# A change to a kernel

A Trainium2 kernel in Tile for eight cores. Each change is traced through the code before it is run; then its result is given, and at the end why.

## The inputs

From the reference program:

~~~python
D_MODEL = 1024
BATCH = 1
SEQ = 1024
DEPTH = 1
GRID_W = 64
WIN_R = 8
WIN_C = 16
NA_HEADS = 8
NA_HEAD_DIM = D_MODEL // 16
NA_WIDTH = NA_HEADS * NA_HEAD_DIM
GLA_HEADS = 4
GLA_DK = D_MODEL // 16
GLA_DV = D_MODEL // 8
GLA_KEY_WIDTH = GLA_HEADS * GLA_DK
GLA_VAL_WIDTH = GLA_HEADS * GLA_DV
GLA_RANK = 16
GLA_TAU = 16.0
HGRN_HEADS = 4
HGRN_DK = 128
HGRN_DV = D_MODEL // 8
HGRN_KEY_WIDTH = HGRN_HEADS * HGRN_DK
HGRN_VAL_WIDTH = HGRN_HEADS * HGRN_DV
CHUNK = 16
N_BRANCHES = 3
PROJ_SIZES = (NA_WIDTH, NA_WIDTH, NA_WIDTH,
              GLA_KEY_WIDTH, GLA_KEY_WIDTH, GLA_VAL_WIDTH, GLA_VAL_WIDTH, 2 * GLA_RANK,
              HGRN_KEY_WIDTH, 2 * HGRN_KEY_WIDTH, HGRN_VAL_WIDTH, HGRN_VAL_WIDTH,
              N_BRANCHES * D_MODEL)
PROJ_WIDTH = sum(PROJ_SIZES)
FFN_HIDDEN = ((8 * D_MODEL // 3 + 255) // 256) * 256
N_MOD = 6
RMS_EPS = 1e-6
NEG_INF = -1e30
F_FLOOR = 1e-30
kernel_name = 'hybrid_na_gla_hgrn2_encoder'
_drawn_inputs = setup_float32
def setup_float32(seed: int = 0) -> dict:
    key = jax.random.key(0)
    ks = jax.random.split(key, 24)
    nrm = lambda k, shape, scale: jax.random.normal(k, shape, jnp.float32) * scale
    return {
        'x': nrm(ks[0], (BATCH, SEQ, D_MODEL), 1.0),
        'c': nrm(ks[1], (BATCH, D_MODEL), 1.0),
        'w_ada': nrm(ks[2], (DEPTH, D_MODEL, N_MOD * D_MODEL), D_MODEL ** -0.5),
        'b_ada': nrm(ks[3], (DEPTH, N_MOD * D_MODEL), 0.02),
        'norm1_w': 1.0 + nrm(ks[4], (DEPTH, D_MODEL), 0.02),
        'w_in': nrm(ks[5], (DEPTH, D_MODEL, PROJ_WIDTH), D_MODEL ** -0.5),
        'na_rpb': nrm(ks[6], (DEPTH, NA_HEADS, 2 * WIN_R - 1, 2 * WIN_C - 1), 0.1),
        'gla_lr_up': nrm(ks[7], (DEPTH, 2, GLA_RANK, GLA_KEY_WIDTH), GLA_RANK ** -0.5),
        'gla_lr_bias': nrm(ks[8], (DEPTH, 2, GLA_KEY_WIDTH), 0.02),
        'gla_norm_w': 1.0 + nrm(ks[9], (DEPTH, GLA_DV), 0.02),
        'hgrn_lb_logits': nrm(ks[10], (DEPTH, 2 * HGRN_KEY_WIDTH), 1.0),
        'hgrn_norm_w': 1.0 + nrm(ks[11], (DEPTH, HGRN_DV), 0.02),
        'w_proj_na': nrm(ks[12], (DEPTH, NA_WIDTH, D_MODEL), NA_WIDTH ** -0.5),
        'w_proj_gla': nrm(ks[13], (DEPTH, GLA_VAL_WIDTH, D_MODEL), GLA_VAL_WIDTH ** -0.5),
        'w_proj_hgrn': nrm(ks[14], (DEPTH, HGRN_VAL_WIDTH, D_MODEL), HGRN_VAL_WIDTH ** -0.5),
        'w_out': nrm(ks[15], (DEPTH, D_MODEL, D_MODEL), D_MODEL ** -0.5),
        'norm2_w': 1.0 + nrm(ks[16], (DEPTH, D_MODEL), 0.02),
        'w_ffn_gate': nrm(ks[17], (DEPTH, D_MODEL, FFN_HIDDEN), D_MODEL ** -0.5),
        'w_ffn_up': nrm(ks[18], (DEPTH, D_MODEL, FFN_HIDDEN), D_MODEL ** -0.5),
        'w_ffn_down': nrm(ks[19], (DEPTH, FFN_HIDDEN, D_MODEL), FFN_HIDDEN ** -0.5),
        'final_norm_w': 1.0 + nrm(ks[20], (D_MODEL,), 0.02),
    }
def setup_float32(seed=0):
    import zlib
    import numpy as np
    out = dict(_drawn_inputs(seed))
    spreads = {}
    factors = {'norm1_w': 4.489,
     'na_rpb': 79.175,
     'gla_lr_bias': 22.076,
     'gla_norm_w': 25.45,
     'hgrn_norm_w': 26.31,
     'norm2_w': 17.354,
     'final_norm_w': 24.605}
    for name, (base, spread) in spreads.items():
        noise = np.random.default_rng([zlib.crc32(name.encode()), seed]).standard_normal(out[name].shape)
        drawn = base * np.exp(spread * noise) if base else spread * noise
        out[name] = __import__('jax').numpy.asarray(drawn.astype(out[name].dtype))
    for name, factor in factors.items():
        out[name] = (out[name] * factor).astype(out[name].dtype)
    return out
def setup_inputs():
    return {k: jnp.asarray(v).astype(jnp.bfloat16) for k, v in setup_float32(0).items()}
~~~

## The kernel

This version passes the check below. Parts that the changes do not touch are left out, as marked.

~~~python
import numpy as np
import ml_dtypes
import concourse.bass as bass
from concourse import libnrt, mybir
from concourse.kernels.custom_comms.mesh import (
    tile_mesh_allgather_device,
    tile_mesh_alltoall_device,
)
BF = mybir.dt.bfloat16
F32 = mybir.dt.float32
U8 = mybir.dt.uint8
AF = mybir.ActivationFunctionType
OP = mybir.AluOpType
AX = mybir.AxisListType
CORES = ("core_a", "core_b", "hbm")
ALL = [list(range(8))]
D = 1024
FH = 2816
def input_shard_spec():
    return {
        "na_rpb": (None, CORES, None, None),
    }
def _consts():
# ... lines 24 to 26 left out
    for d in range(2):
        cc = c if d == 0 else 63 - c
        cs = np.clip(cc - 8, 0, 48)
        for base, n, d0 in ((0, 896, -3), (896, 640, -2)):
            j = np.arange(n)
            delta, rk, kc = j // 128 + d0, (j % 128) // 64, j % 64
            kcc = kc if d == 0 else 63 - kc
            ok = (kcc[None] >= cs[:, None]) & (kcc[None] < cs[:, None] + 16)
            if base:
                diff = 2 * delta[None] + rk[None] - rq[:, None]
                lo, hi = (-4, 3) if d == 0 else (-3, 4)
                ok &= (diff >= lo) & (diff <= hi)
            dm[d, :, base : base + n] = np.where(ok, 3.0e38, -1e30)
# ... lines 40 to 44 left out
    lm = np.zeros((128, 6, 32), np.uint8)
    jj, ii = (p % 32)[:, None], np.arange(32)[None]
    lm[:, 0] = jj == ii
    for n in range(5):
# ... lines 49 to 52 left out
    b = ml_dtypes.bfloat16
    return (
        dm.astype(b),
        np.concatenate([eye, rev, f64], 1).astype(b),
        perm.astype(b),
        lm.reshape(128, 192),
        eye,
    )
def kernel(tc, ins, outs):
    nc = tc.nc
    V, S, G, T, SP = nc.vector, nc.scalar, nc.gpsimd, nc.tensor, nc.sync
    out = outs[0]
    dm, ij, perm, lm, eyef = _consts()
    dm_d = nc.inline_tensor(dm, name="c_dm")
    ij_d = nc.inline_tensor(ij, name="c_ij")
    perm_d = nc.inline_tensor(perm, name="c_perm")
    lm_d = nc.inline_tensor(lm, name="c_lm")
    eye_d = nc.inline_tensor(eyef, name="c_eye")
    mod_g = nc.dram_tensor("mod_g", [4096], F32)
    rp_d = nc.dram_tensor("rp_d", [640], BF)
    pid = nc.partition_id()
    rev = pid // 4
    h4 = pid % 4
    w_in = ins["w_in"][0]
    wv = w_in.rearrange("(k p) n -> p k n", p=128)
    from contextlib import ExitStack
    es = ExitStack()
    with es:
        cst = es.enter_context(tc.sbuf_pool(name="cst", bufs=1))
        pp = es.enter_context(tc.psum_pool(name="pp", bufs=1))
        def bank(dt=F32, n=512):
            return pp.tile([128, n], dt, tag="a", bufs=4, name="ps_a")
        def bank2():
            return pp.tile([128, 1024], F32, tag="s2", bufs=2, name="ps_s2")
        NB = 13
        wpool = es.enter_context(tc.sbuf_pool(name="wst", bufs=NB))
        cnt = {"alloc": 0, "rel": 0}
        def slot_tile():
            assert cnt["alloc"] - NB < cnt["rel"], "slot still in use"
            cnt["alloc"] += 1
            return wpool.tile([128, 4096], BF, tag="w", name="w")
        half = cst.tile([128, 16], F32, name="half")
        G.memset(half[:], -0.5)
        dmy = cst.tile([128, 1], F32, name="dmy")
        G.memset(dmy[:], 1.0)
        early = es.enter_context(ExitStack())
        ep = early.enter_context(tc.sbuf_pool(name="early", bufs=1, side="right"))
        wa = slot_tile()[:, 0:2048].rearrange("p (k n) -> p k n", k=8)
        xr = [slot_tile()[:].rearrange("p (t n) -> p t n", t=4) for _ in range(2)]
        xT = [slot_tile()[:].rearrange("p (k n) -> p k n", k=8) for _ in range(2)]
        wfA = slot_tile()[:].rearrange("p (k n) -> p k n", k=8)
        wfB = slot_tile()[:, 0 : 8 * 336].rearrange("p (k n) -> p k n", k=8)
        wa2 = slot_tile()[:].rearrange("p (k n) -> p k n", k=8)
        wav = ins["w_ada"][0].rearrange("(k p) n -> p k n", p=128)
        man = tc.manual_schedule()
        man.__enter__()
        c8 = ep.tile([8, 128], BF, name="c8")
        SP.dma_start(out=c8[:], in_=ins["c"][0].rearrange("(k p) -> k p", p=128))
        for i in range(2):
            (S if i else SP).dma_start(
                out=wa[:, 4 * i : 4 * i + 4, :], in_=wav[:, 4 * i : 4 * i + 4, bass.ds(pid * 256, 256)]
            )
        idj = cst.tile([128, 384], BF, name="idj")
        G.dma_start(out=idj[:], in_=ij_d[:, :])
        I, J, F64 = idj[:, 0:128], idj[:, 128:256], idj[:, 256:384]
        ba = ep.tile([1, 256], BF, name="ba")
        G.dma_start(out=ba[:], in_=ins["b_ada"][:, bass.ds(pid * 256, 256)])
        eyeF = cst.tile([128, 128], F32, name="eyeF")
        eye8 = eyeF[0:8, 0:8]
        G.dma_start(out=eyeF[:], in_=eye_d[:, :])
        pm = cst.tile([128, 128], BF, name="pm")
        G.dma_start(out=pm[:], in_=perm_d[bass.ds(rev, 1), :, :].rearrange("o p n -> p (o n)"))
        nst = cst.tile([16, 128], BF, name="nst")
        G.dma_start(out=nst[0:8, :], in_=ins["norm1_w"][0].rearrange("(k p) -> k p", p=128))
        G.dma_start(out=nst[8:16, :], in_=ins["norm2_w"][0].rearrange("(k p) -> k p", p=128))
        rp = ep.tile([1, 2, 640], BF, name="rp")
# ... lines 129 to 132 left out
        def load_x(t):
            row = rev * (7 - 2 * t) + t
            return SP.dma_start(out=xr[t // 4][:, t % 4, :], in_=x[bass.ds(row * 128, 128), :])
        for t in range(8):
            load_x(t)
        th = ep.tile([8, 128], F32, name="th")
        ca8 = ep.tile([8, 128], BF, name="ca8")
        S.activation(out=th[:], in_=c8[:], func=AF.Sigmoid)
        V.tensor_tensor(out=ca8[:], in0=th[:], in1=c8[:], op=OP.mult)
        psb = bank(BF, 1024)
        T.transpose(out=psb[:, 0:8], in_=ca8[:], identity=idj[0:8, 0:8])
        ca = cst.tile([128, 8], BF, name="ca")
        V.tensor_copy(out=ca[:], in_=psb[:, 0:8])
        ml = ep.tile([1, 256], F32, name="ml")
        ps0 = bank()
        for k in range(8):
            T.matmul(ps0[0:1, 0:256], lhsT=ca[:, k : k + 1], rhs=wa[:, k, :], start=k == 0, stop=k == 7)
        cnt["rel"] = 1
        gate = V.tensor_tensor(out=ml[:], in0=ps0[0:1, 0:256], in1=ba[:], op=OP.add)
        mrow = ep.tile([8, 256], F32, name="mrow")
        tile_mesh_allgather_device(tc, mrow[:], ml[:], "R p f -> S (R p) f", replica_groups=ALL)
        def after(inst, dep):
            tc.add_manual_dep(
                inst.ins, dep.ins.name,
                mybir.DependencyInfo(mybir.DependencyClass.Sync, mybir.DependencyReason.DATA),
                reason="bulk loads stay behind the modulation exchange",
            )
# ... lines 160 to 171 left out
        xo = cst.tile([128, D], BF, name="xo")
# ... lines 173 to 178 left out
        ssq = ep.tile([128, 16], F32, name="ssq")
        rst = ep.tile([128, 16], F32, name="rst")
        def rstd(dst, src, n, eps=1e-6):
            G.tensor_scalar(out=src, in0=src, scalar1=1.0 / n, scalar2=eps, op0=OP.mult, op1=OP.add)
            G.tensor_tensor(out=dst, in0=src, in1=half[:, 0 : src.shape[1]], op=OP.pow)
        junk = ep.tile([128, D], BF, name="junk")
        xoT = ep.tile([128, 8, 128], BF, name="xoT")
        junk2 = xoT[:].rearrange("p k n -> p (k n)")
        def sumsq(eng, src, col):
            if eng is S:
                S.activation(out=junk[:], in_=src, func=AF.Square, accum_out=ssq[:, col : col + 1])
            else:
                V.scalar_tensor_tensor(
                    out=junk2, in0=src, scalar=1.0, in1=src, op0=OP.mult, op1=OP.mult,
                    accum_out=ssq[:, col : col + 1],
                )
        xoT = ep.tile([128, 8, 128], BF, name="xoT")
        def dgm(col, pmat):
            dg = ep.tile([128, 128], BF, name="dg", bufs=4)
            V.tensor_scalar_mul(out=dg[:], in0=pmat, scalar1=rst[:, col : col + 1])
            return dg
        def tmm(src, dg):
            pss = []
            for g in range(2):
                ps = bank() if g else bank2()
                for kk in range(4):
                    k = g * 4 + kk
                    T.matmul(
                        ps[:, kk * 128 : kk * 128 + 128],
                        lhsT=src[:, k * 128 : k * 128 + 128], rhs=dg[:], start=True, stop=True,
                    )
                pss.append(ps)
            return pss
        def evac(pss, col, dst):
            for g in range(2):
                i = pss[g][:, 0:512].rearrange("p (k n) -> p k n", k=4)
                if g == 0 or col % 4 == 3:
                    S.copy(out=dst(g), in_=i)
                else:
                    V.tensor_copy(out=dst(g), in_=i)
        def xsrc(t):
            return xo[:] if t == 8 else xr[t // 4][:, t % 4, :]
        def stats(*grp):
            for t in grp:
                sumsq(S if t % 2 else V, xsrc(t), t)
            rstd(rst[:, grp[0] : grp[-1] + 1], ssq[:, grp[0] : grp[-1] + 1], D)
        def xdst(t):
            return lambda g: xT[t // 4][:, g * 4 : g * 4 + 4, (t % 4) * 128 : (t % 4) * 128 + 128]
        hT = xT
        def modulate(hf):
            for k in range(8):
                if k % 8 in (3, 6, 7):
                    S.activation(out=hT[hf][:, k, :], in_=xT[hf][:, k, :], func=AF.Identity,
                                 scale=A1[:, k : k + 1], bias=ab[:, k : k + 1])
                else:
                    V.tensor_scalar(out=hT[hf][:, k, :], in0=xT[hf][:, k, :], scalar1=A1[:, k : k + 1],
                                    scalar2=ab[:, k : k + 1], op0=OP.mult, op1=OP.add)
        rfl = rp[:, 0, 64:529]
        rfa = rfl.ap
# ... lines 238 to 253 left out
        lmk = cst.tile([128, 192], U8, name="lmk")
        G.dma_start(out=lmk[:], in_=lm_d[:, :])
        lru = cst.tile([16, 64], BF, name="lru")
# ... lines 257 to 262 left out
        lrb16 = cst.tile([128, 1], BF, name="lrb16")
# ... lines 264 to 271 left out
        nwb = cst.tile([128, 256], BF, name="nwb")
        G.dma_start(out=nwb[:, 0:128], in_=ins["gla_norm_w"][0:1, :].partition_broadcast(128))
        G.dma_start(out=nwb[:, 128:256], in_=ins["hgrn_norm_w"][0:1, :].partition_broadcast(128))
        ab = cst.tile([128, 48], F32, name="ab")
        nwc = cst.tile([128, 16], F32, name="nwc")
        A1 = cst.tile([128, 8], F32, name="A1")
        A2 = cst.tile([128, 8], F32, name="A2")
        psb = bank(BF, 1024)
        T.transpose(out=psb[:, 0:16], in_=nst[:], identity=idj[0:16, 0:16])
        V.tensor_copy(out=nwc[:], in_=psb[:, 0:16])
        ps = bank()
        for j in range(2):
            T.transpose(out=ps[:, j * 8 : j * 8 + 8], in_=mrow[:, j * 128 : j * 128 + 128], identity=eye8)
        V.tensor_copy(out=ab[:, 0:16].rearrange("p (r j) -> p j r", j=2),
                      in_=ps[:, 0:16].rearrange("p (j r) -> p j r", j=2))
        V.scalar_tensor_tensor(out=A1[:], in0=ab[:, 8:16], scalar=1.0, in1=nwc[:, 0:8], op0=OP.add, op1=OP.mult)
# ... lines 288 to 295 left out
        Gt = cst.tile([128, D], BF, name="Gt")
        braw = Gt[:, 0:896]
        msk = cst.tile([128, 1536], BF, name="msk")
# ... lines 299 to 311 left out
        hoT = cst.tile([128, 8, 128], BF, name="hoT")
        def own():
            evac(tmm(xo[:], d8), 8, lambda g: xoT[:, g * 4 : g * 4 + 4, :])
            for k in range(8):
                G.tensor_scalar(out=hoT[:, k, :], in0=xoT[:, k, :], scalar1=A1[:, k : k + 1],
                                scalar2=ab[:, k : k + 1], op0=OP.mult, op1=OP.add)
# ... lines 318 to 322 left out
        for c0 in [5664 + 512 * j for j in range(5)] + [2560, 5152, 8224]:
# ... lines 324 to 332 left out
        for j0 in range(0, 22, 4):
            nj = min(4, 22 - j0)
            specs.append((dv[:, j0 : j0 + nj, :], nj, D))
        wts = []
        def pump():
            while len(wts) < len(specs) and cnt["alloc"] - NB < cnt["rel"]:
                src, k, n = specs[len(wts)]
                t = slot_tile()[:, 0 : k * n].rearrange("p (k n) -> p k n", k=k)
                SP.dma_start(out=t, in_=src)
                wts.append(t)
        def release(n=1):
            cnt["rel"] += n
            pump()
        lin = es.enter_context(ExitStack())
        lp = lin.enter_context(tc.sbuf_pool(name="lin", bufs=1, reuse_waits="tile"))
        W = (1024, 512)
        qr = [lp.tile([128, W[b]], BF, name=f"qr{b}") for b in range(2)]
        qP = [lp.tile([128, W[b]], BF, name=f"qP{b}") for b in range(2)]
        kS = [lp.tile([128, W[b]], BF, name=f"kS{b}") for b in range(2)]
        Tl = [{1 << n: lp.tile([128, W[b] >> n], F32, name=f"T{b}_{n}") for n in range(8)} for b in range(2)]
        S32 = [lp.tile([128, 256], BF, name=f"S32{b}") for b in range(2)]
        PT = [lp.tile([128, 8, 128], BF, name=f"PT{b}") for b in range(2)]
        vt = lp.tile([128, 8, 336], BF, name="vt")
# ... lines 356 to 358 left out
        send = cst.tile([128, 8, 320], BF, name="send")
        qz = lp.tile([128, D], BF, name="qz")
        kq = lp.tile([128, D], BF, name="kq")
        G.memset(qz[0:64, :], 0.0)
        lrb = cst.tile([128, 1], F32, name="lrb")
        nwh = cst.tile([128, 256], F32, name="nwh")
        def proj(c0, hf):
            ps = bank()
            for k in range(8):
                T.matmul(ps[:], lhsT=wfA[:, k, c0 : c0 + 128], rhs=hT[hf][:, k, :], start=k == 0, stop=k == 7)
            return ps
        ml2 = cst.tile([1, 512], F32, name="ml2")
        ba2 = cst.tile([1, 512], BF, name="ba2")
        G.dma_start(out=ba2[:], in_=ins["b_ada"][:, bass.ds(2048 + pid * 512, 512)])
        mrow2 = cst.tile([8, 512], F32, name="mrow2")
        a = Tl[0][1]
        def hgrn_mm(hf):
            return proj(0, hf), proj(128, hf)
        def hgrn_post(hf, pss):
            sl = slice(hf * 512, hf * 512 + 512)
            ps = pss[0]
            sg = lp.tile([128, 512], F32, tag="sg", name="sg", bufs=2)
            S.activation(out=sg[:], in_=ps[:], func=AF.Sigmoid)
            V.tensor_scalar_max(out=a[:, sl], in0=sg[:], scalar1=1e-30)
            S.activation(out=kS[0][:, sl], in_=ps[:], func=AF.Sigmoid, scale=-1.0)
            ps = pss[1]
            sg = lp.tile([128, 512], F32, tag="sg", name="sg", bufs=2)
            S.activation(out=sg[:], in_=ps[:], func=AF.Sigmoid)
            V.tensor_tensor(out=qr[0][:, sl], in0=ps[:], in1=sg[:], op=OP.mult)
            V.tensor_tensor(out=qP[0][:, sl], in0=qr[0][:, sl], in1=a[:, sl], op=OP.mult)
        def vproj(c):
            ps = bank()
            for k in range(8):
                T.matmul(ps[:, 0:336], lhsT=hT[c // 4][:, k, (c % 4) * 128 : (c % 4) * 128 + 128],
                         rhs=wfB[:, k, :], start=k == 0, stop=k == 7)
            S.copy(out=vt[:, c, :], in_=ps[:, 0:336])
        def prt(br, c):
            return slice(0, 128) if br == 0 else slice(c // 4 * 64, c // 4 * 64 + 64)
        def qc(src, br, c):
            b0 = c * 128 if br == 0 else (c % 4) * 128
            return src[br][prt(br, c), b0 : b0 + 128]
        def kc(br, c):
            return qc(kS, br, c)
        def lbank(br, w):
            ps = bank2() if br else bank()
            off = lambda c: c // 4 * 512 + c % 4 * w if br else c * w
            if br:
                v = ps[:].rearrange("p (g x) -> p g x", g=2)[:, :, 0 : 4 * w].rearrange("p g (n i) -> p g n i", i=w)
            else:
                v = ps[:, 0 : 8 * w].rearrange("p (g n i) -> p g n i", g=2, i=w)
            return ps, off, v
        def small(level, src, br):
            ps, off, v = lbank(br, 32)
# ... lines 412 to 418 left out
            V.copy_predicated(
                out=S32[br][:].rearrange("p (g n i) -> p g n i", g=2, i=32),
                mask=lmk[:, level * 32 : level * 32 + 32].unsqueeze(1).unsqueeze(1).to_broadcast([128, 2, 4, 32]),
                data=v,
            )
        def update(h, br):
            nb = W[br] // (2 * h)
            tl = Tl[br][h]
            tv = tl[:].rearrange("p (n t) -> p n t", t=2)
            qv = qP[br][:].rearrange("p (n t h) -> p n t h", t=2, h=h)[:, :, 1, :]
            V.tensor_tensor(out=qv, in0=qv, in1=tv[:, :, 0:1].to_broadcast([128, nb, h]), op=OP.mult)
            kv = kS[br][:].rearrange("p (n t h) -> p n t h", t=2, h=h)[:, :, 0, :]
            V.tensor_tensor(out=kv, in0=kv, in1=tv[:, :, 1:2].to_broadcast([128, nb, h]), op=OP.mult)
        def decays(br):
            for n in range(7):
                tv = Tl[br][1 << n][:].rearrange("p (n t) -> p n t", t=2)
                G.tensor_tensor(out=Tl[br][2 << n][:], in0=tv[:, :, 0], in1=tv[:, :, 1], op=OP.mult)
        def lin_levels(br):
            small(0, qr, br)
            yield
            for n in range(5):
                small(n + 1, qP, br)
                update(1 << n, br)
                yield
            for b in range(4):
                G.tensor_copy(out=PT[br][32 * b : 32 * b + 32, :, 32 * b : 32 * b + 32],
                              in_=S32[br][32 * b : 32 * b + 32, :].rearrange("p (c i) -> p c i", c=8))
            ps, off, v = lbank(br, 32)
            for c in range(8):
                kk, qq = kc(br, c), qc(qP, br, c)
                o = off(c)
                for b in (0, 64):
                    T.matmul(ps[b : b + 32, o : o + 32], lhsT=kk[:, b : b + 32],
                             rhs=qq[:, b + 32 : b + 64], start=True, stop=True,
                             tile_position=(prt(br, c).start, b))
            update(32, br)
            for b in (0, 64):
                S.copy(out=PT[br][b : b + 32, :, b + 32 : b + 64].rearrange("p (g n) i -> p g n i", g=2),
                       in_=v[b : b + 32])
            yield
            ps, off, v = lbank(br, 64)
            for c in range(8):
                kk, qq = kc(br, c), qc(qP, br, c)
                T.matmul(ps[0:64, off(c) : off(c) + 64], lhsT=kk[:, 0:64], rhs=qq[:, 64:128],
                         start=True, stop=True, tile_position=(prt(br, c).start, 0))
            update(64, br)
            S.copy(out=PT[br][0:64, :, 64:128].rearrange("p (g n) i -> p g n i", g=2), in_=v[0:64])
            yield
        KT = [lp.tile([128, 8, 128 >> b], BF, name=f"KT{b}") for b in range(2)]
        Sb = [lp.tile([128, 8, 128], BF, name=f"Sb{b}") for b in range(2)]
        st = [[lp.tile([128, 128], F32, name=f"st{br}{i}") for i in range(4)] for br in range(2)]
        vs = [slice(192, 320), slice(64, 192)]
        so = [192, 64]
        def lin_out(br):
            w = 128 >> br
            def kt(c0, c1, eng):
                psb = bank(BF, 1024)
                for c in range(c0, c1):
                    p = prt(br, c)
                    T.transpose(out=psb[:, c * w : c * w + w], in_=kc(br, c), identity=idj[p, p])
                (eng.copy if eng is S else eng.tensor_copy)(
                    out=KT[br][:, c0:c1, :], in_=psb[:, c0 * w : c1 * w].rearrange("p (c i) -> p c i", i=w)
                )
            def outs(c):
                ps = bank()
                T.matmul(ps[:, 0:128], lhsT=PT[br][:, c, :], rhs=vt[:, c, vs[br]], start=True, stop=c == 0)
                if c:
                    T.matmul(ps[:, 0:128], lhsT=qc(qP, br, c), rhs=Sb[br][prt(br, c), c, :], start=False, stop=True,
                             tile_position=(prt(br, c).start, 0))
                slot = rev * (7 - 2 * c) + c
                S.copy(out=send[:, bass.ds(slot, 1), so[br] : so[br] + 128],
                       in_=ps[:, 0:128].unsqueeze(1))
            if br:
                kt(0, 4, V)
                kt(4, 7, S)
            else:
                kt(0, 7, S)
            yield
            prod = []
            for c0, c1 in ((0, 4), (4, 7)):
                ps = bank2() if br else bank()
                for c in range(c0, c1):
                    p = prt(br, c)
                    T.matmul(ps[p, (c - c0) * 128 : (c - c0 + 1) * 128], lhsT=KT[br][:, c, :],
                             rhs=vt[:, c, vs[br]], start=True, stop=True, tile_position=(0, p.start))
                prod.append(ps)
            outs(0)
            yield
            for c in range(7):
                p = prt(br, c)
                pd = prod[c // 4][p, (c % 4) * 128 : (c % 4) * 128 + 128]
                cur, nxt = st[br][c % 4], st[br][(c + 1) % 4]
                tcol = c if br == 0 else c % 4
                if c == 0:
                    V.tensor_copy(out=nxt[p, :], in_=pd)
                else:
                    V.scalar_tensor_tensor(out=nxt[p, :], in0=cur[p, :], scalar=Tl[br][128][p, tcol : tcol + 1],
                                           in1=pd, op0=OP.mult, op1=OP.add)
                if br == 1 and c == 3:
                    V.tensor_copy(out=nxt[64:128, :], in_=nxt[0:64, :])
                p = prt(br, c + 1)
                if br:
                    G.tensor_copy(out=Sb[br][p, c + 1, :], in_=nxt[p, :])
                else:
                    S.copy(out=Sb[br][p, c + 1, :], in_=nxt[p, :])
                if br:
                    outs(c + 1)
                yield
            if br == 0:
                for c in range(1, 8):
                    outs(c)
                    if c % 2:
                        yield
        lrT = lp.tile([16, D], BF, name="lrT")
        def gla_qk(hf):
            ps = proj(256, hf)
            o = slice(hf * 64, hf * 64 + 64)
            S.mul(out=qr[1][o, :], in_=ps[0:64, :], mul=0.125)
            S.copy(out=kS[1][o, :], in_=ps[64:128, :])
        def gla_decay():
            psb = bank(BF, 1024)
            for c in range(8):
                T.transpose(out=psb[0:16, c * 128 : c * 128 + 128], in_=vt[:, c, 320:336], identity=I)
            S.copy(out=lrT[:], in_=psb[0:16, :])
            yield
            zp = bank()
            for hf in range(2):
                T.matmul(zp[hf * 64 : hf * 64 + 64, :], lhsT=lru[:],
                         rhs=lrT[:, hf * 512 : hf * 512 + 512], start=True, stop=True)
            za = lp.tile([128, 512], F32, tag="sg", bufs=2, name="za")
            zb = lp.tile([128, 512], F32, tag="sg", bufs=2, name="zb")
            S.activation(out=za[:], in_=zp[:], func=AF.Abs, bias=lrb[:])
            V.tensor_scalar(out=zb[:], in0=zp[:], scalar1=lrb[:], scalar2=0.0, op0=OP.add, op1=OP.min)
            S.activation(out=za[:], in_=za[:], func=AF.Exp, scale=-1.0)
            S.activation(out=za[:], in_=za[:], func=AF.Ln, bias=1.0)
            G.tensor_tensor(out=zb[:], in0=zb[:], in1=za[:], op=OP.subtract)
            S.activation(out=Tl[1][1][:], in_=zb[:], func=AF.Exp, scale=1.0 / 16)
        def na_qk(hf):
            sl = slice(hf * 512, hf * 512 + 512)
            ps = proj(384, hf)
            S.mul(out=qz[64:128, sl], in_=ps[0:64, :], mul=0.125)
            S.copy(out=kq[:, sl], in_=ps[:])
        nm = lp.tile([128, 8], F32, name="nm")
        sm = lp.tile([128, 8], F32, name="sm")
        ri = lp.tile([128, 8], F32, name="ri")
        def na_win(t):
            if t < 2:
                return 0, 4, (3 - t) * 128
            if t > 5:
                return 4, 4, (7 - t) * 128
            return t - 2, 5, 896
        naP = {}
        def na_a(t):
            lo, nk, b0 = na_win(t)
            ps = bank2()
            for j0 in range(0, nk, 4):
                w = min(4, nk - j0) * 128
                o = j0 * 128
                T.matmul(ps[:, o : o + w], lhsT=F64, rhs=bia[:, b0 + o : b0 + o + w], start=True, stop=False)
                T.matmul(ps[:, o : o + w], lhsT=qz[:, t * 128 : t * 128 + 128],
                         rhs=kq[:, (lo + j0) * 128 : (lo + j0) * 128 + w], start=False, stop=True)
            w = nk * 128
            V.tensor_reduce(out=nm[:, t : t + 1], in_=ps[:, 0:w], axis=AX.X, op=OP.max, negate=True)
            P = lp.tile([128, 640], BF, name="P", bufs=3)
            S.activation(out=P[:, 0:w], in_=ps[:, 0:w], func=AF.Exp, bias=nm[:, t : t + 1],
                         accum_out=sm[:, t : t + 1])
            naP[t] = P
        def na_b(t):
            lo, nk, b0 = na_win(t)
            w = nk * 128
            P = naP[t]
            V.reciprocal(out=ri[:, t : t + 1], in_=sm[:, t : t + 1])
            psb = bank(BF, 1024)
            for j in range(nk):
                T.transpose(out=psb[:, j * 128 : j * 128 + 128], in_=P[:, j * 128 : j * 128 + 128], identity=I)
            Pt = lp.tile([128, 640], BF, name="Pt", bufs=2)
            if t % 2:
                S.copy(out=Pt[:, 0:w], in_=psb[:, 0:w])
            else:
                V.tensor_copy(out=Pt[:, 0:w], in_=psb[:, 0:w])
            naP[t] = Pt
        def na_c(t):
            lo, nk, b0 = na_win(t)
            Pt = naP[t]
            po = bank()
            for j in range(nk):
                T.matmul(po[:, 0:64], lhsT=Pt[:, j * 128 : j * 128 + 128], rhs=vt[:, lo + j, 0:64],
                         start=j == 0, stop=j == nk - 1)
            slot = rev * (7 - 2 * t) + t
            S.mul(out=send[:, bass.ds(slot, 1), 0:64], in_=po[:, 0:64].unsqueeze(1), mul=ri[:, t : t + 1])
        gt = cst.tile([128, 3072], BF, name="gt")
        def gates(i):
            w = wts[{5: 7, 6: 5, 7: 6}.get(i, i)]
            ps = bank()
            for k in range(8):
                T.matmul(ps[:], lhsT=hoT[:, k, :], rhs=w[:, k, :], start=k == 0, stop=k == 7)
            release()
            if i < 6:
                S.activation(out=gt[:, i * 512 : (i + 1) * 512], in_=ps[:], func=AF.Tanh, scale=0.5)
            else:
                i -= 6
                t1 = cst.tile([128, 512], F32, name="t1")
                S.activation(out=t1[:], in_=ps[:], func=AF.Tanh, scale=0.5)
                V.scalar_tensor_tensor(out=t1[:], in0=t1[:], scalar=1.0, in1=ps[:], op0=OP.add, op1=OP.mult)
                V.tensor_tensor(
                    out=Gt[:, i * 512 : i * 512 + 512].rearrange("p (h n) -> p h n", h=4),
                    in0=t1[:].rearrange("p (h n) -> p h n", h=4),
                    in1=nwh[:, i * 128 : i * 128 + 128].unsqueeze(1).to_broadcast([128, 4, 128]),
                    op=OP.mult,
                )
        h0 = hgrn_mm(0)
        p6, p7 = tmm(xsrc(6), d6), tmm(xsrc(7), d7)
        evac(p6, 6, xdst(6))
        evac(p7, 7, xdst(7))
        modulate(1)
        hgrn_post(0, h0)
        stats(8)
        cnt["rel"] = 3
        pump()
        vproj(0)
        vproj(1)
        h1 = hgrn_mm(1)
        d8 = dgm(8, I)
        hgrn_post(1, h1)
        decays(0)
        vproj(2)
        H = lin_levels(0)
        next(H)
        own()
        vproj(3)
        next(H)
        vproj(4)
        V.tensor_copy(out=lrb[:], in_=lrb16[:])
        vproj(5)
        next(H)
        vproj(6)
        vproj(7)
        next(H)
        gla_qk(0)
        GD = gla_decay()
        next(GD)
        V.tensor_tensor(out=bia[:, 896:1536], in0=braw[:, 128:768], in1=msk[:, 896:1536], op=OP.min)
        V.tensor_tensor(out=bia[:, 0:896], in0=braw, in1=msk[:, 0:896], op=OP.min)
        V.tensor_scalar_mul(out=nwh[:], in0=nwb[:], scalar1=0.5)
        next(H)
        gla_qk(1)
        next(GD, None)
        decays(1)
        next(H)
        na_qk(0)
        next(H)
        na_qk(1)
        next(H)
        na_a(0)
        ps0 = bank()
        for kk in range(8):
            T.matmul(ps0[0:1, :], lhsT=ca[:, kk : kk + 1], rhs=wa2[:, kk, :], start=kk == 0, stop=kk == 7)
        V.tensor_tensor(out=qP[1][:], in0=qr[1][:], in1=Tl[1][1][:], op=OP.mult)
        V.tensor_tensor(out=ml2[:], in0=ps0[0:1, :], in1=ba2[:], op=OP.add)
        tile_mesh_allgather_device(tc, mrow2[:], ml2[:], "R p f -> S (R p) f", replica_groups=ALL)
        G.dma_start(out=mod_g[:].rearrange("(r f) -> r f", r=8), in_=mrow2[:])
        release(5)
        na_a(1)
        na_b(0)
        GL = lin_levels(1)
        HO = lin_out(0)
        for k in range(8):
            next(GL)
            next(HO, None)
            if k < 6:
                na_a(k + 2)
            next(HO, None)
            if k < 7:
                na_b(k + 1)
            if 0 < k < 4:
                next(HO, None)
            na_c(k)
            if k in (2, 5, 6, 7):
                gates({2: 0, 5: 1, 6: 2, 7: 3}[k])
        GO = lin_out(1)
        next(GO)
        gates(4)
        for _ in GO:
            pass
        lin.close()
        early.close()
        wk = es.enter_context(tc.sbuf_pool(name="wk", bufs=1, reuse_waits="tile"))
        recv = wk.tile([128, 8, 320], BF, name="recv")
        tile_mesh_alltoall_device(tc, recv[:], send[:], replica_groups=ALL)
        rna = wk.tile([128, 8, 64], BF, name="rna")
        G.tensor_copy(out=rna[:], in_=recv[:, :, 0:64])
        g2b = wk.tile([128, D], F32, name="g2b")
        fnw = wk.tile([128, D], BF, name="fnw")
        gates(6)
        hx = wk.tile([128, 8, 129], BF, name="hx")
        g1a = wk.tile([128, 8], F32, name="g1a")
        ps = bank()
        for j in range(4):
            T.transpose(out=ps[:, j * 8 : j * 8 + 8], in_=mrow2[:, j * 128 : j * 128 + 128], identity=eye8)
        V.tensor_copy(out=ab[:, 16:48].rearrange("p (r j) -> p j r", j=4),
                      in_=ps[:, 0:32].rearrange("p (j r) -> p j r", j=4))
        V.scalar_tensor_tensor(out=A2[:], in0=ab[:, 32:40], scalar=1.0, in1=nwc[:, 8:16], op0=OP.add, op1=OP.mult)
        V.tensor_tensor(out=g1a[:], in0=A2[:], in1=ab[:, 16:24], op=OP.mult)
        V.tensor_copy(out=hx[:, :, 128:129], in_=ab[:, 24:32].unsqueeze(2))
        yT = wk.tile([128, 3, 4, 128], BF, name="yT")
        pscs = []
        for br, o in ((0, 64), (1, 192)):
            ps = bank2()
            T.matmul(ps[:, 0:512], lhsT=I, rhs=recv[:, 0:4, o : o + 128], start=True, stop=False)
            T.matmul(ps[:, 0:512], lhsT=J, rhs=recv[:, 4:8, o : o + 128], start=False, stop=True)
            pscs.append(ps)
        psn = bank()
        for f in range(4):
            T.matmul(psn[:, f * 128 : f * 128 + 128], lhsT=rna[:, 2 * f : 2 * f + 2, :].rearrange("p a b -> p (a b)"),
                     rhs=I if f < 2 else J, start=True, stop=True)
        pxo = bank(BF, 1024)
        for k in range(8):
            T.transpose(out=pxo[:, k * 128 : k * 128 + 128], in_=xo[:, k * 128 : k * 128 + 128], identity=I)
        gates(7)
        ss = wk.tile([128, 8], F32, name="ss")
        rs = wk.tile([128, 8], F32, name="rs")
        y = wk.tile([128, D], BF, name="y")
        for br in range(2):
            sq = wk.tile([128, 512], F32, name="sq", bufs=2)
            S.activation(out=sq[:], in_=pscs[br][:, 0:512], func=AF.Square)
            V.tensor_reduce(out=ss[:, br * 4 : br * 4 + 4], in_=sq[:].rearrange("p (h n) -> p h n", h=4),
                            axis=AX.X, op=OP.add)
            rstd(rs[:, br * 4 : br * 4 + 4], ss[:, br * 4 : br * 4 + 4], 128)
        S.copy(out=yT[:, 0, :, :], in_=psn[:].rearrange("p (k n) -> p k n", k=4))
        xoT2 = wk.tile([128, 8, 128], BF, name="xoT2")
        S.copy(out=xoT2[:], in_=pxo[:].rearrange("p (k n) -> p k n", k=8))
        xoA = wk.tile([128, 8, 128], F32, name="xoA", tag="bigA")
# ... lines 751 to 756 left out
        )
        gates(5)
        S.activation(out=dmy[:], in_=half[:, 0:1], func=AF.Silu)
        wp, wo = wts[8:11], wts[11:13]
        mb = {}
        def wproj(b, n):
            sl = slice(n * 512, n * 512 + 512)
            ps = bank()
            for k in range(4):
                T.matmul(ps[:], lhsT=yT[:, b, k, :], rhs=wp[b][:, k, sl], start=k == 0, stop=k == 3)
            return ps
        def gated(b, n, ps):
            m = wk.tile([128, 512], BF, name=f"m{b}{n}")
            V.scalar_tensor_tensor(out=m[:], in0=gt[:, b * 1024 + n * 512 : b * 1024 + n * 512 + 512],
                                   scalar=1.0, in1=ps[:], op0=OP.add, op1=OP.mult)
            mb[b, n] = m
        def ynorm(br):
            for h in range(4):
                f = br * 512 + h * 128
                V.scalar_tensor_tensor(out=y[:, f : f + 128], in0=pscs[br][:, h * 128 : h * 128 + 128],
                                       scalar=rs[:, br * 4 + h : br * 4 + h + 1], in1=Gt[:, f : f + 128],
                                       op0=OP.mult, op1=OP.mult)
            psb = bank(BF, 1024)
            for h in range(4):
                T.transpose(out=psb[:, h * 128 : h * 128 + 128],
                            in_=y[:, br * 512 + h * 128 : br * 512 + h * 128 + 128], identity=I)
            S.copy(out=yT[:, 1 + br, :, :], in_=psb[:, 0:512].rearrange("p (k n) -> p k n", k=4))
# ... lines 784 to 788 left out
        for b in (1, 2):
            for n in range(2):
                gated(b, n, wproj(b, n))
        release(3)
        mT = wk.tile([128, 8, 128], BF, name="mT")
        for n in range(2):
            ps = bank()
            for kk in range(4):
                for b in range(3):
# ... lines 798 to 800 left out
        x1T = wk.tile([128, 8, 128], F32, name="x1T", tag="bigB")
        sqT = wk.tile([128, 8, 128], BF, name="sqT")
        dT = wk.tile([128, 8, 128], BF, name="dT")
        onec = wk.tile([128, 1], BF, name="onec")
        G.memset(onec[:], 1.0)
        for hf in range(2):
            for c4 in range(4):
                cb = hf * 4 + c4
                p = (bank() if cb % 3 else bank2())[:, 0:128]
                for k in range(8):
                    T.matmul(p, lhsT=wo[k // 4][:, k % 4, cb * 128 : cb * 128 + 128], rhs=mT[:, k, :],
                             start=k == 0, stop=k == 7)
                V.scalar_tensor_tensor(out=hx[:, cb, 0:128], in0=p, scalar=g1a[:, cb : cb + 1],
                                       in1=xoA[:, cb, :], op0=OP.mult, op1=OP.add)
                V.scalar_tensor_tensor(out=x1T[:, cb, :], in0=p, scalar=ab[:, 16 + cb : 17 + cb],
                                       in1=xoT2[:, cb, :], op0=OP.mult, op1=OP.add)
                S.activation(out=sqT[:, cb, :], in_=x1T[:, cb, :], func=AF.Square)
            hs = slice(hf * 4, hf * 4 + 4)
            G.tensor_tensor(out=dT[:, hs, :], in0=x1T[:, hs, :], in1=xoT2[:, hs, :], op=OP.subtract)
        release(2)
        s2 = wk.tile([128, 8], F32, name="s2")
        rbc = wk.tile([128, 128], F32, name="rbc")
        x1 = wk.tile([128, D], F32, name="x1")
        fT = wk.tile([128, 22, 128], BF, name="fT")
        pS = bank2()
        def v3(ps, n):
            return ps[:, 0 : n * 129].rearrange("p (j n) -> p j n", j=n)
        wi = 13
        for j0 in range(0, 22, 4):
            nj = min(4, 22 - j0)
            n3 = min(nj, 3)
            pc = bank2() if nj == 4 else None
            pss, bs = [], wk.tile([128, 8], F32, name="bs", bufs=2)
            for u in range(2):
                w = wts[wi]
                wi += 1
                ps = bank()
                pss.append(ps)
                for j in range(nj):
                    o = pc[:, u * 129 : u * 129 + 129] if j == 3 else ps[:, j * 129 : j * 129 + 129]
                    for k in range(8):
                        T.matmul(o, lhsT=w[:, k, j * 128 : j * 128 + 128], rhs=hx[:, k, :],
                                 start=k == 0, stop=k == 7)
                    if j0 == 0 and u == 1 and j == 2:
                        T.matmul(pS[:, 128:256], lhsT=s2[:, 1:2].to_broadcast([128, 128]), rhs=eyeF[:],
                                 start=True, stop=True)
                        V.tensor_copy(out=rbc[:], in_=pS[:, 128:256])
                release()
                if j0 == 0 and u == 0:
                    for k in range(8):
                        T.matmul(pS[:, 0:1], lhsT=sqT[:, k, :], rhs=onec[:], start=k == 0, stop=k == 7)
                    V.tensor_scalar(out=s2[:, 0:1], in0=pS[:, 0:1], scalar1=1.0 / D, scalar2=1e-6,
                                    op0=OP.mult, op1=OP.add)
                    G.tensor_tensor(out=s2[:, 1:2], in0=s2[:, 0:1], in1=half[:, 0:1], op=OP.pow)
            if j0 == 4:
                psd = bank(BF, 1024)
                for k in range(8):
                    T.transpose(out=psd[:, k * 128 : k * 128 + 128], in_=dT[:, k, :], identity=I)
            ts = [wk.tile([128, 4, 128], F32, name=f"t{u}", bufs=2) for u in range(2)]
            sgl = wk.tile([128, 4, 128], BF, name="sgl", bufs=2)
            rb = rbc[:].unsqueeze(1)
            for u in range(2):
                v = v3(pss[u], n3)
# ... lines 864 to 880 left out
        def down(j, n, lo, hi):
            T.matmul(pd[n, lo][:, 0 : hi - lo], lhsT=fT[:, j, :], rhs=wd[j // 4][:, j % 4, n * 512 + lo : n * 512 + hi],
                     start=j == 0, stop=j == 21)
        x2 = wk.tile([128, D], F32, name="x2", tag="bigA")
        z = wk.tile([128, D], F32, name="z", tag="bigB")
        jk = wk.tile([128, 512], BF, name="jk")
        def resid(n, lo, hi, col, ze):
            sl = slice(n * 512 + lo, n * 512 + hi)
            V.tensor_tensor(out=x2[:, sl], in0=pd[n, lo][:, 0 : hi - lo], in1=g2b[:, sl], op=OP.mult)
            V.tensor_tensor(out=x2[:, sl], in0=x2[:, sl], in1=x1[:, sl], op=OP.add)
            S.activation(out=jk[:, 0 : hi - lo], in_=x2[:, sl], func=AF.Square, scale=1.0 / 32,
                         accum_out=s2[:, col : col + 1])
            ze.tensor_tensor(out=z[:, sl], in0=x2[:, sl], in1=fnw[:, sl], op=OP.mult)
# ... lines 894 to 899 left out
        V.scalar_tensor_tensor(out=s2[:, 5:6], in0=s2[:, 2:3], scalar=1e-6, in1=s2[:, 3:4], op0=OP.add, op1=OP.add)
# ... lines 901 to 903 left out
        V.tensor_tensor(out=s2[:, 6:7], in0=s2[:, 4:5], in1=s2[:, 5:6], op=OP.add)
        G.tensor_tensor(out=s2[:, 7:8], in0=s2[:, 6:7], in1=half[:, 0:1], op=OP.pow)
        of = wk.tile([128, D], BF, name="of")
        S.mul(out=of[:, 0:384], in_=z[:, 0:384], mul=s2[:, 7:8])
        V.tensor_scalar_mul(out=of[:, 384:D], in0=z[:, 384:D], scalar1=s2[:, 7:8])
# ... lines 909 to 942 left out
~~~

## The check

Each version is built for the chip and then run in the instruction-level simulator with its race detector on. The run must end, and the outputs must be finite and agree with the reference within bounds. A version can fail by a data race, a semaphore race, a deadlock, NaN or inf, wrong values, a read of memory that it has not written, or a refusal by the build. The simulator fills memory that was never written with NaN and refuses most reads of bytes that still belong to an earlier tile. Tile gives a tile its slot at its first write; tiles of one tag take their slots in the order in which the code first writes them, while other ready work may be reordered; a deadlock over slots is found when the kernel is built.

## Change 1, to the kernel above

~~~diff
--- before.py
+++ after.py
@@ -80,8 +80,11 @@
     with es:
         cst = es.enter_context(tc.sbuf_pool(name="cst", bufs=1))
         pp = es.enter_context(tc.psum_pool(name="pp", bufs=1))
-        def bank(dt=F32, n=512):
-            return pp.tile([128, n], dt, tag="a", bufs=4, name="ps_a")
+        ring = {"i": 0, "n": 4}
+        def bank(dt=F32, n=512, i=None):
+            if i is None:
+                i = ring["i"] = (ring["i"] + 1) % ring["n"]
+            return pp.tile([128, n], dt, tag=f"a{i}", bufs=1, name="ps_a")
         def bank2():
             return pp.tile([128, 1024], F32, tag="s2", bufs=2, name="ps_s2")
         NB = 13
@@ -607,25 +610,32 @@
             slot = rev * (7 - 2 * t) + t
             S.mul(out=send[:, bass.ds(slot, 1), 0:64], in_=po[:, 0:64].unsqueeze(1), mul=ri[:, t : t + 1])
         gt = cst.tile([128, 3072], BF, name="gt")
+        def gate_steps(ids, b=None):
+            for i in ids:
+                w = wts[{5: 7, 6: 5, 7: 6}.get(i, i)]
+                ps = bank(i=b)
+                for k in range(8):
+                    T.matmul(ps[:], lhsT=hoT[:, k, :], rhs=w[:, k, :], start=k == 0, stop=k == 7)
+                    if k < 7:
+                        yield
+                release()
+                if i < 6:
+                    S.activation(out=gt[:, i * 512 : (i + 1) * 512], in_=ps[:], func=AF.Tanh, scale=0.5)
+                else:
+                    i -= 6
+                    t1 = cst.tile([128, 512], F32, name="t1")
+                    S.activation(out=t1[:], in_=ps[:], func=AF.Tanh, scale=0.5)
+                    V.scalar_tensor_tensor(out=t1[:], in0=t1[:], scalar=1.0, in1=ps[:], op0=OP.add, op1=OP.mult)
+                    V.tensor_tensor(
+                        out=Gt[:, i * 512 : i * 512 + 512].rearrange("p (h n) -> p h n", h=4),
+                        in0=t1[:].rearrange("p (h n) -> p h n", h=4),
+                        in1=nwh[:, i * 128 : i * 128 + 128].unsqueeze(1).to_broadcast([128, 4, 128]),
+                        op=OP.mult,
+                    )
+                yield
         def gates(i):
-            w = wts[{5: 7, 6: 5, 7: 6}.get(i, i)]
-            ps = bank()
-            for k in range(8):
-                T.matmul(ps[:], lhsT=hoT[:, k, :], rhs=w[:, k, :], start=k == 0, stop=k == 7)
-            release()
-            if i < 6:
-                S.activation(out=gt[:, i * 512 : (i + 1) * 512], in_=ps[:], func=AF.Tanh, scale=0.5)
-            else:
-                i -= 6
-                t1 = cst.tile([128, 512], F32, name="t1")
-                S.activation(out=t1[:], in_=ps[:], func=AF.Tanh, scale=0.5)
-                V.scalar_tensor_tensor(out=t1[:], in0=t1[:], scalar=1.0, in1=ps[:], op0=OP.add, op1=OP.mult)
-                V.tensor_tensor(
-                    out=Gt[:, i * 512 : i * 512 + 512].rearrange("p (h n) -> p h n", h=4),
-                    in0=t1[:].rearrange("p (h n) -> p h n", h=4),
-                    in1=nwh[:, i * 128 : i * 128 + 128].unsqueeze(1).to_broadcast([128, 4, 128]),
-                    op=OP.mult,
-                )
+            for _ in gate_steps([i]):
+                pass
         h0 = hgrn_mm(0)
         p6, p7 = tmm(xsrc(6), d6), tmm(xsrc(7), d7)
         evac(p6, 6, xdst(6))
@@ -682,24 +692,35 @@
         na_b(0)
         GL = lin_levels(1)
         HO = lin_out(0)
+        ring["n"] = 3
+        GQ = gate_steps(range(5), 3)
+        def fill(n):
+            for _ in range(n):
+                next(GQ, None)
         for k in range(8):
             next(GL)
             next(HO, None)
             if k < 6:
                 na_a(k + 2)
+            fill(1)
             next(HO, None)
             if k < 7:
                 na_b(k + 1)
             if 0 < k < 4:
                 next(HO, None)
+            fill(1)
             na_c(k)
-            if k in (2, 5, 6, 7):
-                gates({2: 0, 5: 1, 6: 2, 7: 3}[k])
+            fill(1 if k < 6 else 2)
         GO = lin_out(1)
+        fill(2)
         next(GO)
-        gates(4)
+        fill(3)
+        next(GO)
+        fill(1)
         for _ in GO:
-            pass
+            fill(1)
+        fill(40)
+        ring["n"] = 4
         lin.close()
         early.close()
         wk = es.enter_context(tc.sbuf_pool(name="wk", bufs=1, reuse_waits="tile"))
~~~

### Trace

1. The diff, hunk by hunk.
 - Hunk 1: `bank()` stops drawing from one tag "a" with `bufs=4`. It now draws from tags a0 to a3 with `bufs=1` each, picked by the counter `ring["i"] = (ring["i"] + 1) % ring["n"]`, or by an explicit `i`. `bank2` is unchanged.
 - Hunk 2: the body of `gates` becomes the generator `gate_steps(ids, b)`, which yields after each of the 8 matmuls. `gates(i)` exhausts it. stands as is; touched: `hoT`, `wts`, `ps`, `gt`, `Gt`, `t1`, `nwh`, `release`.
 - Hunk 3: `ring["n"] = 3`, and `GQ = gate_steps(range(5), 3)` holds tag a3. `fill` calls are spread over the k loop and the `GO` loop, then `ring["n"] = 4`.

2. PSUM space. The Trainium skill's PSUM page gives 8 banks of 2 KiB per partition. The tags a0..a3 take one bank each: [128, 512] fp32 is 2048 bytes, and [128, 1024] bf16 is 2048 bytes. `s2` takes 2 × 4096 bytes, which is 4 banks. The total is 8, as before. No new space is needed.

3. Gate steps. Five gates at 8 yields each make 40 steps: after each of the first 7 matmuls, then one after the evacuation. `fill(40)` alone would finish them, so `GQ` is exhausted before `ring["n"] = 4` and before `gates(6)`. The matmuls keep `start=k == 0, stop=k == 7`, and a3 is used by nobody else while n is 3, so no foreign `start` clears its bits between steps. `hoT` is written in `own()`, long before. The weights come from `wts[0..4]`. Eight slots were allocated at the start, `cnt["rel"] = 3` followed by `pump()` permits 13 + 3 = 16 allocations, so 8 weight tiles exist, and `release(5)` adds five. `release()` still follows the eighth matmul of each gate. The gate part closes.

4. `gates(i)` with `b=None` calls `bank(i=None)` and takes one ring position. The tile is evacuated before the next `gates` allocates. The arithmetic is unchanged, and `return` to the ring of 4 only changes the modulus.

5. Switch of modulus. If `ring["i"]` is 3 at the switch, the next index is (3 + 1) % 3 = 1; otherwise the count continues below 3. Every index is 0, 1 or 2, so the ring never names a3 inside the region. This one closes.

6. Early use with n = 4. `h0 = hgrn_mm(0)` holds two tiles; `tmm` for 6 and for 7 takes one `bank()` each. These are four different tags. They are evacuated by `evac` and `hgrn_post(0, h0)` before `vproj(0)` asks for the fifth. That order closes.

7. Is there a tile held longer than the ring is wide while n = 3? Candidate: `lin_out(0)`, where `ps = bank2() if br else bank()` with br = 0 appends two `bank()` tiles to `prod`. They are read through `pd = prod[c // 4][...]` in later `next(HO)` calls. The k loop, with x the tag of the first allocation:
 - k = 0: `next(GL)` runs `small(0, qr, 1)`, whose `lbank(1, 32)` uses `bank2`. The first `next(HO)` runs `kt(0, 7, S)`: tag x. `na_a(2)` uses `bank2`.
 - k = 0, second `next(HO)`: prod[0] takes x+1, prod[1] takes x+2, `outs(0)` takes x. Tag x is free after the `S.copy` of `kt`.
 - k = 0, `na_b(1)`: `psb = bank(BF, 1024)` takes x+1, the tag of prod[0]. No read of prod[0] has been written yet.
 - k = 0, `na_c(0)`: `po = bank()` takes x+2, the tag of prod[1], equally unread.
 - k = 1: `next(GL)` is `small(1, qP, 1)`; then `next(HO)` with c = 0 reads prod[0] in `V.tensor_copy(out=nxt[p, :], in_=pd)`. The following two give c = 1 and 2.
 - k = 2: c = 3 (the last read of prod[0]), 4, 5. k = 3: c = 6, the last read of prod[1].

8. How long does the new tile wait? With `bufs=1`, the first write of `psb` in `na_b(1)` needs prod[0]'s slot, and a tile is released only after all its accessors. The last of those is the VectorE read at c = 3, two loop trips later in the code. The old form had four interchangeable slots of one tag: with prod holding two, the slots of `kt` and `outs(0)` became free for `na_b(1)` and `na_c(0)`. The new form ties each request to a fixed tag, whether or not another bank is free.

9. Does that wait close a cycle? In code order:
 - TensorE: transposes of `na_b(1)`, matmuls of `na_c(0)`, then matmuls of `small(1, qP, 1)` at k = 1.
 - VectorE at k = 1: `V.copy_predicated(... data=v)` from that `small`, then the copy at c = 0.
 The transposes of `na_b(1)` wait for the release of prod[0], hence for VectorE c = 0 to 3. VectorE at c = 0 stands behind `copy_predicated`, which needs the matmuls of `small(1)`. Those stand on TensorE behind the transposes. `small` is partly left out, but the printed `data=v` and `lbank` show that it reads a PSUM tile, which only TensorE's products can fill usefully here. The Trainium skill states that matmuls start and complete in program order and that VectorE's queue is strict FIFO, so neither engine steps around its head once the code order is the queue order.

10. Could reordering dissolve it? By data alone, c = 0 to 6 need only `KT`, `vt`, `Tl` and `st`, not `na_b(1)`. A scheduler free to move the prod reads ahead would escape. But this code runs inside `tc.manual_schedule()`, entered by `man.__enter__()`, and no printed line leaves it before the region. The diff's splitting of a gate into single matmuls between other work also fits a written order that is kept. The effect of `manual_schedule` is not printed, so some doubt stays.

11. Remaining places. `lin_out(1)` keeps prod in `bank2`, and its `kt` and `outs` tiles are evacuated at once. Later, with n = 4: `psn`, `pxo` and the tile of `gates(7)` take three tags before `psn` is copied out, which fits. The lines that create `pd` are left out and are not judged.

12. Weighing. The gate generator and bank a3 hold. The fault is in the fixed rotation: `na_b(1)` requests prod[0]'s only slot before prod[0]'s first read in the code, and `na_c(0)` does the same with prod[1]. Bits and values are not reached first, because the slot wait precedes any overwrite. The forecast is a deadlock over slots, found at build, unless the order is looser than the manual schedule suggests.

Verdict before the run: it deadlocks (chance of passing: 17 in 100).

### Result

The version deadlocked.

~~~text
concourse.bass_interp.DeadlockException: Deadlock detected!
Tile ps_a_1055 (needed by I-1056, InstMatmult from kernel.py::596) is waiting for a slot of tag 'a0' of pool 'pp' (bufs=1); all of that tag's slots are held by ps_a_1042.
Tile w_1199 (needed by I-1200, InstDMACopy from kernel.py::344) is waiting for a slot of tag 'w' (without tag= or offset=, a tile's tag is its name) of pool 'wst' (bufs=13); all of that tag's slots are held by w_463, w_465, w_467, w_469, w_471, w_473, w_475, w_477, w_965, w_967, w_969, w_971, w_973.
If the tiles on a line above must be live at the same time, raise bufs= for their tag or give some of them another tag.
Core 0, ins I-1057, InstMatmult from kernel.py::596 deadlocked waiting for instruction I-1056, InstMatmult from kernel.py::596 to start in instruction I-1057
Core 0, ins I-1058, InstMatmult from kernel.py::596 deadlocked waiting for instruction I-1056, InstMatmult from kernel.py::596 to start in instruction I-1058
Core 0, ins I-1061, InstTensorCopy from kernel.py::599 deadlocked waiting for instruction I-1059, InstMatmult from kernel.py::596 to complete in instruction I-1061
Core 0, ins I-1061, InstTensorCopy from kernel.py::599 deadlocked waiting for instruction I-1056, InstMatmult from kernel.py::596 to complete in instruction I-1061
Core 0, ins I-1061, InstTensorCopy from kernel.py::599 deadlocked waiting for instruction I-1057, InstMatmult 
~~~

## Trying a fix

Steps 7 and 8 found it: ps_a_1055 is the `psb` of `na_b(1)`, ps_a_1042 is prod[0], their common tag is a0, and I-1056 is the first transpose. A repair can let a request take whichever bank is free. The wait of w_1199 likely follows from the same stall.

~~~diff
--- before.py
+++ after.py
@@ -81,9 +81,6 @@
         cst = es.enter_context(tc.sbuf_pool(name="cst", bufs=1))
         pp = es.enter_context(tc.psum_pool(name="pp", bufs=1))
-        ring = {"i": 0, "n": 4}
-        def bank(dt=F32, n=512, i=None):
-            if i is None:
-                i = ring["i"] = (ring["i"] + 1) % ring["n"]
-            return pp.tile([128, n], dt, tag=f"a{i}", bufs=1, name="ps_a")
+        def bank(dt=F32, n=512):
+            return pp.tile([128, n], dt, tag="a", bufs=4, name="ps_a")
         def bank2():
             return pp.tile([128, 1024], F32, tag="s2", bufs=2, name="ps_s2")
@@ -611,8 +608,8 @@
             S.mul(out=send[:, bass.ds(slot, 1), 0:64], in_=po[:, 0:64].unsqueeze(1), mul=ri[:, t : t + 1])
         gt = cst.tile([128, 3072], BF, name="gt")
-        def gate_steps(ids, b=None):
+        def gate_steps(ids):
             for i in ids:
                 w = wts[{5: 7, 6: 5, 7: 6}.get(i, i)]
-                ps = bank(i=b)
+                ps = bank()
                 for k in range(8):
                     T.matmul(ps[:], lhsT=hoT[:, k, :], rhs=w[:, k, :], start=k == 0, stop=k == 7)
@@ -693,6 +690,5 @@
         GL = lin_levels(1)
         HO = lin_out(0)
-        ring["n"] = 3
-        GQ = gate_steps(range(5), 3)
+        GQ = gate_steps(range(5))
         def fill(n):
             for _ in range(n):
@@ -721,5 +717,4 @@
             fill(1)
         fill(40)
-        ring["n"] = 4
         lin.close()
         early.close()
~~~

With one tag of four slots, prod holds two, the open gate one, and `kt`, `outs`, `na_b` and `na_c` take the fourth in turn, each evacuated before the next request is written. PSUM stays at 8 banks, and each gate still accumulates in a slot of its own. The risk is the exact count of four while prod lives. The tail allocates as in the passing kernel, so little else can be hidden. Chance of passing: 93 in 100.

The patched version passed the check.

The run confirms that four slots of one tag carry the two products, the open gate and one short-lived tile to the end; the patched version was not run on a chip. The patch cures the fault. It keeps `gate_steps` and all the fills, but gives up the fixed tags and the bank reserved for gates. While both products and a gate tile live, `outs`, `na_b` and `na_c` share one slot, so each waits for the evacuation of the one before it; the tile of `kt` is written before the products and leaves them that slot. By this count the reserved bank need not have been given up in the region: one tag of three slots beside it also holds the two products and one short-lived tile. That form was not run.

## Why change 1 failed

A tile with `bufs=1` frees its slot only after its last reader, and here the engines follow the written order; the Trainium skill gives the strict FIFO of VectorE. Before the change, tag "a" with `bufs=4` let a request take any slot already free. The printed lines close the cycle without `small`: c = 1 stands on VectorE behind the `V.tensor_reduce` of `na_a(3)`, whose matmuls queue behind the blocked transposes.

On a chip. The build stops while the instructions are being ordered, so no program exists and nothing reaches a chip.

The trace in hindsight. The forecast was right, and steps 7 to 9 decided it. Step 9 rested partly on the left-out body of `small`; the printed `V.tensor_reduce` of `na_a(3)` removes that dependence. Step 10 left the effect of `manual_schedule` in doubt; the deadlock shows that no reordering dissolved the wait. Step 3's count of weight tiles, 8 plus 5, matches the 13 holders listed for `w`. The second clash, `na_c(0)` on the tag of `prod[1]`, was not reached; in the patched version both requests take whichever slot of the one tag is free.

To carry over. When one tag with several slots is split into single-slot tags taken in rotation under a written order, look for any tile still unread when the rotation comes back to its tag, and check whether its last read waits for the new tile's writer, by data or behind other work in its engine's queue.
